# Per-head scale factors of the query/key normalisation: how they are formed on the Vector engine and spread over partitions by TensorE

A Trainium2 kernel in raw Bass, reviewed for correctness before it was run.

## The reference

~~~python
import jax, jax.numpy as jnp
from jax import lax
import numpy as np
D_MODEL = 1024
BATCH = 1
SEQ = 256
DEPTH = 2
GRID_W = 64
N_META = 16
HEAD_DIM = 64
N_Q_HEADS = D_MODEL // HEAD_DIM
N_KV_HEADS = 4
GROUP = N_Q_HEADS // N_KV_HEADS
QKV_WIDTH = (N_Q_HEADS + 2 * N_KV_HEADS) * HEAD_DIM
Q_BLOCK = 128
ROPE_AXIS = HEAD_DIM // 2
ROPE_THETA = 10000.0
D_RNN = D_MODEL
N_RG_BLOCKS = 4
RG_BW = D_RNN // N_RG_BLOCKS
CONV_W = 4
CONV_LEFT = 2
RG_C = 8.0
D_FF = 2816
N_ATTN = (DEPTH + 1) // 2
N_REC = DEPTH // 2
NORM_EPS = 1e-6
kernel_name = "hybrid_gqa_rglru_macaron_encoder"
def rms_norm(x, g):
    xf = x.astype(jnp.float32)
    y = xf * lax.rsqrt(jnp.mean(xf * xf, axis=-1, keepdims=True) + NORM_EPS)
    return (y * g.astype(jnp.float32)).astype(x.dtype)
def swiglu(x, w_in, w_out):
    h = x @ w_in
    return (jax.nn.silu(h[..., :D_FF]) * h[..., D_FF:]) @ w_out
def axial_rope_tables(n_tok):
    rows = n_tok // GRID_W
    row = jnp.repeat(jnp.arange(rows, dtype=jnp.float32), GRID_W)
    col = jnp.tile(jnp.arange(GRID_W, dtype=jnp.float32), rows)
    zeros = jnp.zeros((N_META,), jnp.float32)
    row = jnp.concatenate([zeros, row])
    col = jnp.concatenate([zeros, col])
    inv = 1.0 / (ROPE_THETA ** (jnp.arange(0, ROPE_AXIS, 2, dtype=jnp.float32) / ROPE_AXIS))
    theta = jnp.concatenate([row[:, None] * inv, col[:, None] * inv], axis=-1)
    return jnp.cos(theta), jnp.sin(theta)
def apply_rope(x, cos, sin):
    shape = (1, cos.shape[0]) + (1,) * (x.ndim - 3) + (ROPE_AXIS,)
    c = cos.reshape(shape).astype(x.dtype)
    s = sin.reshape(shape).astype(x.dtype)
    x1, x2 = x[..., :ROPE_AXIS], x[..., ROPE_AXIS:]
    return jnp.concatenate([x1 * c - x2 * s, x1 * s + x2 * c], axis=-1)
def attention_mixer(x, w_qkv, q_gain, k_gain, w_o, cos, sin):
    B, L, _ = x.shape
    qkv = x @ w_qkv
    q = qkv[..., :N_Q_HEADS * HEAD_DIM].reshape(B, L, N_KV_HEADS, GROUP, HEAD_DIM)
    k = qkv[..., N_Q_HEADS * HEAD_DIM:(N_Q_HEADS + N_KV_HEADS) * HEAD_DIM].reshape(B, L, N_KV_HEADS, HEAD_DIM)
    v = qkv[..., (N_Q_HEADS + N_KV_HEADS) * HEAD_DIM:].reshape(B, L, N_KV_HEADS, HEAD_DIM)
    q = apply_rope(rms_norm(q, q_gain), cos, sin) * (HEAD_DIM ** -0.5)
    k = apply_rope(rms_norm(k, k_gain), cos, sin)
    def attend(qb):
        s = jnp.einsum('bqhgd,bkhd->bhgqk', qb, k).astype(jnp.float32)
        p = jax.nn.softmax(s, axis=-1).astype(v.dtype)
        return jnp.einsum('bhgqk,bkhd->bqhgd', p, v)
    o_meta = attend(q[:, :N_META])
    n_real = L - N_META
    n_blk = n_real // Q_BLOCK
    qr = q[:, N_META:].reshape(B, n_blk, Q_BLOCK, N_KV_HEADS, GROUP, HEAD_DIM).swapaxes(0, 1)
    o_real = lax.map(attend, qr).swapaxes(0, 1).reshape(B, n_real, N_KV_HEADS, GROUP, HEAD_DIM)
    o = jnp.concatenate([o_meta, o_real], axis=1).reshape(B, L, N_Q_HEADS * HEAD_DIM)
    return o @ w_o
def _lin_combine(left, right):
    a1, b1 = left
    a2, b2 = right
    return a1 * a2, a2 * b1 + b2
def recurrent_mixer(x, w_in, conv_w, conv_b, gate_w, gate_b, lam, w_out):
    B, L, _ = x.shape
    u = x @ w_in
    gate = jax.nn.gelu(u[..., :D_RNN])
    xr = u[..., D_RNN:]
    xp = jnp.pad(xr, ((0, 0), (CONV_LEFT, CONV_W - 1 - CONV_LEFT), (0, 0)))
    xc = conv_b + sum(xp[:, j:j + L] * conv_w[j] for j in range(CONV_W))
    xb = xc.reshape(B, L, N_RG_BLOCKS, RG_BW)
    g = jnp.einsum('blhi,dghij->dgblhj', xb, gate_w).reshape(2, 2, B, L, D_RNN)
    g = jax.nn.sigmoid((g + gate_b[:, :, None, None, :]).astype(jnp.float32))
    r, i = g[:, 0], g[:, 1]
    log_a = -RG_C * r * jax.nn.softplus(-lam.astype(jnp.float32))[:, None, None, :]
    a = jnp.exp(log_a)
    b = jnp.sqrt(-jnp.expm1(2.0 * log_a)) * i * xc.astype(jnp.float32)[None]
    _, h_f = lax.associative_scan(_lin_combine, (a[0], b[0]), axis=1)
    _, h_b = lax.associative_scan(_lin_combine, (a[1], b[1]), axis=1, reverse=True)
    y = (h_f + h_b).astype(x.dtype) * gate
    return y @ w_out
def setup_inputs(seed: int = 0) -> dict:
    key = jax.random.key(seed)
    ks = jax.random.split(key, 20)
    nrm = lambda k, shape, fan_in: jax.random.normal(k, shape, jnp.float32) * (fan_in ** -0.5)
    a0 = jax.random.uniform(ks[14], (N_REC, 2, D_RNN), jnp.float32, 0.9, 0.999)
    return {
        "x": jax.random.normal(ks[0], (BATCH, SEQ, D_MODEL), jnp.float32),
        "meta_tokens": jax.random.normal(ks[1], (N_META, D_MODEL), jnp.float32),
        "norm_gains": 1.0 + 0.05 * jax.random.normal(ks[2], (DEPTH, 6, D_MODEL), jnp.float32),
        "ffn_w_in": nrm(ks[3], (DEPTH, 2, D_MODEL, 2 * D_FF), D_MODEL),
        "ffn_w_out": nrm(ks[4], (DEPTH, 2, D_FF, D_MODEL), D_FF),
        "attn_w_qkv": nrm(ks[5], (N_ATTN, D_MODEL, QKV_WIDTH), D_MODEL),
        "attn_q_gain": 1.0 + 0.05 * jax.random.normal(ks[6], (N_ATTN, HEAD_DIM), jnp.float32),
        "attn_k_gain": 1.0 + 0.05 * jax.random.normal(ks[7], (N_ATTN, HEAD_DIM), jnp.float32),
        "attn_w_o": nrm(ks[8], (N_ATTN, N_Q_HEADS * HEAD_DIM, D_MODEL), N_Q_HEADS * HEAD_DIM),
        "rec_w_in": nrm(ks[9], (N_REC, D_MODEL, 2 * D_RNN), D_MODEL),
        "rec_conv_w": nrm(ks[10], (N_REC, CONV_W, D_RNN), CONV_W),
        "rec_conv_b": 0.01 * jax.random.normal(ks[11], (N_REC, D_RNN), jnp.float32),
        "rec_gate_w": nrm(ks[12], (N_REC, 2, 2, N_RG_BLOCKS, RG_BW, RG_BW), RG_BW),
        "rec_gate_b": 0.01 * jax.random.normal(ks[13], (N_REC, 2, 2, D_RNN), jnp.float32),
        "rec_lambda": jnp.log(a0) - jnp.log1p(-a0),
        "rec_w_out": nrm(ks[15], (N_REC, D_RNN, D_MODEL), D_RNN),
    }
def reference(x, meta_tokens, norm_gains, ffn_w_in, ffn_w_out, attn_w_qkv, attn_q_gain,
              attn_k_gain, attn_w_o, rec_w_in, rec_conv_w, rec_conv_b, rec_gate_w,
              rec_gate_b, rec_lambda, rec_w_out):
    B, n_tok, _ = x.shape
    h = jnp.concatenate([jnp.broadcast_to(meta_tokens.astype(x.dtype)[None], (B, N_META, D_MODEL)), x], axis=1)
    cos, sin = axial_rope_tables(n_tok)
    for layer in range(DEPTH):
        g = norm_gains[layer]
        h = h + 0.5 * rms_norm(swiglu(rms_norm(h, g[0]), ffn_w_in[layer, 0], ffn_w_out[layer, 0]), g[1])
        hn = rms_norm(h, g[2])
        if layer % 2 == 0:
            j = layer // 2
            m = attention_mixer(hn, attn_w_qkv[j], attn_q_gain[j], attn_k_gain[j], attn_w_o[j], cos, sin)
        else:
            j = layer // 2
            m = recurrent_mixer(hn, rec_w_in[j], rec_conv_w[j], rec_conv_b[j], rec_gate_w[j],
                                rec_gate_b[j], rec_lambda[j], rec_w_out[j])
        h = h + rms_norm(m, g[3])
        h = h + 0.5 * rms_norm(swiglu(rms_norm(h, g[4]), ffn_w_in[layer, 1], ffn_w_out[layer, 1]), g[5])
    return h[:, N_META:]
_drawn_inputs = setup_inputs
def setup_inputs(seed=0):
    import zlib
    import numpy as np
    out = dict(_drawn_inputs(seed))
    spreads = {}
    factors = {'rec_conv_b': 4.296, 'rec_gate_b': 34.252}
    for name, (base, spread) in spreads.items():
        noise = np.random.default_rng([zlib.crc32(name.encode()), seed]).standard_normal(out[name].shape)
        drawn = base * np.exp(spread * noise) if base else spread * noise
        out[name] = __import__('jax').numpy.asarray(drawn.astype(out[name].dtype))
    for name, factor in factors.items():
        out[name] = (out[name] * factor).astype(out[name].dtype)
    return out
~~~

## The kernel before

This version passed the check below.

Parts that the change does not touch are left out, as marked.

~~~python
from contextlib import ExitStack
import numpy as np
import concourse.bass as bass
from concourse import mybir
ALU = mybir.AluOpType
ACT = mybir.ActivationFunctionType
F32 = mybir.dt.float32
F32R = mybir.dt.float32r
AX_X = mybir.AxisListType.X
P = 128
D = 1024
KC = D // P
SEQ = 256
META = 16
L = SEQ + META
FF = 2816
FC = FF // P
HD = 64
NKV = 4
GROUP = 4
QT_N = D // P
KT_N = NKV * HD // P
QKT = KT_N + QT_N
CONVW = 4
CONVL = 2
NB = 4
GRID_W = 64
THETA = 10000.0
EPS = 1e-6
WEIGHT_SLOTS = 4
UNIT_TILES = 16
OUT_K = (6, 6, 5, 5)
TOK = [(0, P), (P, P), (2 * P, L - 2 * P)]
KT = 96
KTOK = [0, KT, L - KT]
OVERLAP = 2 * KT - KTOK[2]
FFN_IN_UNITS = FC
FFN_OUT_UNITS = 4 * len(OUT_K)
FFN_UNITS = FFN_IN_UNITS + FFN_OUT_UNITS
U_QKV = FFN_UNITS
U_WO = U_QKV + 6
U_FFN = [0, U_WO + 4, U_WO + 4 + FFN_UNITS, 0]
U_REC = U_FFN[2] + FFN_UNITS
REC_ORDER = ["x0", "x1", "e0", "g0", "g1", "x2", "x3", "e1", "g2", "g3", "e2", "e3"]
U_ROUT = U_REC + len(REC_ORDER)
U_FFN[3] = U_ROUT + 4
UNITS = U_FFN[3] + FFN_UNITS
GAIN = lambda layer, i, c: (layer * 6 + i) * KC + c
V_CONVW, V_CONVB, V_GATEB, V_LAM, V_QG, V_KG = 0, 32, 40, 72, 88, 89
VB = 90
C_ID, C_ONES, C_BONES, C_ROT, C_COS, C_SIN = 0, P, P + 1, P + 3, 2 * P + 3, 2 * P + 3 + L
C_N = 2 * P + 3 + 2 * L
NPROJ = 6
TILES_S = 9
def shape_constants():
    c = np.zeros((P, C_N), np.float32)
    c[:, C_ID:C_ID + P] = np.eye(P)
    half = HD // 2
    for m in range(P):
        if m % HD < half:
            c[m + half, C_ROT + m] = -1.0
        else:
            c[m - half, C_ROT + m] = 1.0
    for half_tile in range(2):
        c[half_tile * HD:(half_tile + 1) * HD, C_BONES + half_tile] = 1.0 / HD
    c[:, C_ONES] = 1.0 / D
    inv = (np.float32(1.0) / (np.float32(THETA) ** (np.arange(0, half, 2, dtype=np.float32) / np.float32(half)))).astype(np.float32)
# ... lines 68 to 77 left out
def build(nc, x, meta, gains, ffn_in, ffn_out, w_qkv, q_gain, k_gain, w_o, rec_in, conv_w, conv_b,
          gate_w, gate_b, lam, rec_out, consts, out):
    ctx = ExitStack()
    with ctx:
        def sb(name, shape, dt=F32):
            return ctx.enter_context(nc.sbuf_tensor(name, shape, dt))
        def sem(name):
            return ctx.enter_context(nc.semaphore(name))
# ... lines 86 to 89 left out
        wl = sb("wl", [P, WEIGHT_SLOTS, UNIT_TILES * P], F32R)
        mg = sb("mg", [P, KC, L])
        cst = sb("cst", [P, C_N])
        vec_a = sb("vec_a", [P, 96])
# ... lines 94 to 101 left out
        r = sb("r", [P, L])
        rc_pre = sb("rc_pre", [KT, 3])
        rc_post = sb("rc_post", [KT, 3])
        rsq = sb("rsq", [KT, 3])
        hs = sb("hs", [KT, QKT, 3, 2])
        warm = sb("warm", [1, 2])
        small = sb("small", [P, 8, 16])
# ... lines 109 to 114 left out
        prow = sb("prow", [P, 4, L])
        with nc.sbuf_tensor("ah", [P, FC, L], F32R) as ah, nc.sbuf_tensor("al", [P, FC, L], F32R) as al:
            pass
        with nc.sbuf_tensor("tok_in", [P, 3, D], F32) as tok_in, nc.sbuf_tensor("vrow", [96, 2, P], F32) as vrow, \
                nc.sbuf_tensor("tok_out", [P, 2, D], F32) as tok_out:
            pass
        with nc.sbuf_tensor("qt", [P, QT_N, L], F32) as qt, nc.sbuf_tensor("kd", [P, NKV, L], F32) as kd, \
                nc.sbuf_tensor("vt", [KT, 3, NKV * HD], F32) as vt, nc.sbuf_tensor("pt", [KT, 2, 3, GROUP, L], F32) as pt:
            pass
        with nc.sbuf_tensor("xch", [P, 2, 2, L], F32R) as xch, nc.sbuf_tensor("xcl", [P, 2, 2, L], F32R) as xcl, \
                nc.sbuf_tensor("xc", [P, 2, 2, L], F32) as xc, nc.sbuf_tensor("gr", [P, 2, 2, 2, L], F32) as gr, \
                nc.sbuf_tensor("gi", [P, 2, 2, 2, L], F32) as gi, nc.sbuf_tensor("gw", [P, 2, 2, 2, L], F32) as gw, \
                nc.sbuf_tensor("gm", [P, 2, 2, 2, L], F32) as gm:
            pass
        ctx.enter_context(nc.sbuf_tensor("region", [P, 2 * FC * L], F32))
        bank = [ctx.enter_context(nc.psum_tensor(f"bank{i}", [P, 512], F32)) for i in range(8)]
        SUM_POST, SUM_PRE = bank[6], bank[7]
        SC = 384
        QSUM, ROTB, QSCALE = bank[5], bank[6], bank[7]
        S_BANK = (bank[0], bank[1], bank[6], bank[7])
        ident = cst[:, C_ID:C_ID + P]
        rotm = cst[:, C_ROT:C_ROT + P]
        head_mean_w = cst[:, C_BONES:C_BONES + 2]
        mean_w = cst[:, C_ONES:C_ONES + 1]
        cos = cst[:, C_COS:C_COS + L]
        sin = cst[:, C_SIN:C_SIN + L]
        qp, qs, qn, qc = tmp[:, 0:2, :], tmp[:, 2:4, :], tmp[:, 4:6, :], tmp[:, 6:8, :]
        hs_wide = mg[0:KT, :, :].rearrange("p k l -> p (k l)")[:, 0:2 * 3 * P].rearrange("p (b c g o) -> p b c g o", b=2, c=3, g=2)
        gp, sl, up, aa = qp, qs, qn, qc
        ys = tmp
        s_in, s_vec = sem("gains_landed"), sem("vectors_landed")
        table_loaded, warm_set = sem("table_loaded"), sem("warm_set")
        s_rope = sem("rotary_tables_landed")
        s_xin = sem("tokens_landed")
        landed = [sem(f"landed{i}") for i in range(WEIGHT_SLOTS)]
        wh_ready, w_ready, out_unit_used = sem("wh_ready"), sem("w_ready"), sem("out_unit_used")
        vecs_t, x_trans = sem("vecs_transposed"), sem("x_transposed")
        lam_a, lam_v = sem("lambda_act"), sem("lambda_dve")
        h_ready, xh_ready, x_ready = sem("h_ready"), sem("xh_ready"), sem("x_ready")
        hsq_ready, hacc_step, pre_sum, pre_root, rc_ready, r_spread, r_ready = (sem(n) for n in (
            "hsq_ready", "hacc_step", "pre_sum", "pre_root", "rc_ready", "r_spread", "r_ready"))
        gu_done, gate_scaled, silu_done, up_scaled, a_full, ah_ready, a_ready = (sem(n) for n in (
            "gu_done", "gate_scaled", "silu_done", "up_scaled", "a_full", "ah_ready", "a_ready"))
        proj_done, sq_ready, mg_ready, acc_step, post_sum, post_root, rt_ready, rt_spread, mg_scaled = (sem(n) for n in (
            "proj_done", "sq_ready", "mg_ready", "acc_step", "post_sum", "post_root", "rt_ready", "rt_spread", "mg_scaled"))
        qk_done, q_squared, q_gained, q_sum, q_step, q_root, q_rot, q_cos, q_sin, q_roped, q_spread, q_final = (sem(n) for n in (
            "qk_done", "q_squared", "q_gained", "q_sum", "q_step", "q_root", "q_rot", "q_cos", "q_sin", "q_roped", "q_spread", "q_final"))
        v_done, rsq_ready, v_ready, k_dup = (sem(n) for n in ("v_done", "rsq_ready", "v_ready", "k_dup"))
        s_done, nmax_ready, p_exp, p_inv, p_norm, t_done, pt_ready, pv_done, oh_ready, o_ready = (sem(n) for n in (
            "s_done", "nmax_ready", "p_exp", "p_inv", "p_norm", "t_done", "pt_ready", "pv_done", "oh_ready", "o_ready"))
        xr_done, pad_zero, xr_scaled, conv_step, xch_ready, xcl_ready = (sem(n) for n in (
            "xr_done", "pad_zero", "xr_scaled", "conv_step", "xch_ready", "xcl_ready"))
        g_done, sig_done, exp_done, tanh_done, rec_step, root_done, ix_done, b_done, scan_done, ysum_done = (sem(n) for n in (
            "g_done", "sig_done", "exp_done", "tanh_done", "rec_step", "root_done", "ix_done", "b_done", "scan_done", "ysum_done"))
        e_done, e_scaled, gelu_done, y_full, yh_ready, y_ready = (sem(n) for n in (
# ... lines 170 to 185 left out
        FFN_OF_PROJ = {0: 0, 2: 1, 3: 2, 5: 3}
        X_OF_FFN = (0, 2, 3, 5)
        PRE_GAIN = [(0, 0), (0, 2), (0, 4), (1, 0), (1, 2), (1, 4)]
        POST_GAIN = [(0, 1), (0, 3), (0, 5), (1, 1), (1, 3), (1, 5)]
        PROJ_BANKS = {n: ((4, 5), (0, 1), (0, 1), (2, 3)) if n in FFN_OF_PROJ else ((0, 1), (2, 3), (4, 5), (0, 1)) for n in range(NPROJ)}
        PROJ_T0 = [META if n >= 4 else 0 for n in range(NPROJ)]
        FFN_T0 = [0, 0, 0, META]
        ACC = 8
        def turned_tile(a):
            j, t = divmod(a, TILES_S)
            src = bank[2 + a % 2][0:KT, 0:3 * P]
            if t == 0:
                return pt[:, j % 2, :, :, 2 * P:L], src.rearrange("p (c g q) -> p c g q", c=3, g=GROUP)[:, :, :, 16:32]
# ... lines 199 to 202 left out
        REC_BANKS = {"x0": bank[0:2], "x1": bank[2:4], "e0": bank[4:6], "x2": bank[2:4], "x3": bank[4:6],
                     "e1": bank[2:4], "e2": bank[4:6], "e3": bank[2:4]}
        GATE_BANKS = (bank[0], bank[1], bank[6], bank[7])
        block = ctx.enter_context(nc.Block())
        @block.sync
        def _(sp):
            def load(u, it, kn, src):
                if u >= WEIGHT_SLOTS:
                    sp.wait_ge(w_ready, u - WEIGHT_SLOTS + 1 + WEIGHT_SLOTS * it)
                dst = raw[:, slot(u), 0:kn * 256].rearrange("p (k c) -> p k c", k=kn)
                sp.dma_start(dst, src).then_inc(landed[slot(u)], 16)
            def ffn(n):
                u0 = U_FFN[n]
# ... lines 216 to 228 left out
                with sp.Fori(0, 4) as it:
                    k0 = 0
                    for j, kn in enumerate(OUT_K):
                        load(u0 + FFN_IN_UNITS + j, it, kn, vout[:, k0:k0 + kn, bass.ds(256 * it, 256)])
                        k0 += kn
            def vectors():
# ... lines 235 to 238 left out
                for row, gain in ((V_QG, q_gain), (V_KG, k_gain)):
                    sp.dma_start(vrow[row:row + 1, 1, :].rearrange("a (n p) -> a n p", n=2),
                                 gain.rearrange("(a b p) -> a b p", a=1, b=1).broadcast_to([1, 2, HD])).then_inc(s_vec, 16)
                sp.dma_start(cst[:, C_ROT:C_N], consts[:, C_ROT:C_N]).then_inc(s_rope, 16)
            sp.dma_start(tok_in[META:P, 0, :], x[0:P - META, :]).then_inc(s_xin, 16)
# ... lines 244 to 246 left out
            v = w_qkv.rearrange("(k p) c -> p k c", p=P)
            for j, c0 in enumerate((1024, 1280, 0, 256, 512, 768)):
                load(U_QKV + j, 0, KC, v[:, :, c0:c0 + 256])
            v = w_o.rearrange("(k p) c -> p k c", p=P)
# ... lines 251 to 254 left out
            v = rec_in.rearrange("(k p) c -> p k c", p=P)
            for j, what in enumerate(REC_ORDER):
                n, u = int(what[1]), U_REC + j
                if what[0] == "g":
                    sp.wait_ge(w_ready, u - WEIGHT_SLOTS + 1)
                    dst = raw[:, slot(u), :].rearrange("p (g k c) -> p g k c", g=4, k=2)
                    for g in range(4):
                        sp.dma_start(dst[:, g], gate_w[g // 2, g % 2, n].rearrange("(k p) c -> p k c", p=P)).then_inc(landed[slot(u)], 16)
                else:
                    c0 = (D if what[0] == "x" else 0) + 256 * n
# ... lines 265 to 268 left out
            ffn(3)
            for half in range(2):
                cols = slice(D // 2 * half, D // 2 * (half + 1))
                for t in range(2):
                    sp.wait_ge(out_copied[t], half + 1)
                    sp.dma_start(out[t * P:(t + 1) * P, cols], tok_out[:, t, cols]).then_inc(s_out, 16)
            sp.wait_ge(s_out, 16 * 4)
        @block.tensor
        def _(pe):
            def product(dst, u, tile, mh, ml, first, last):
                a = wh[:, slot(u), tile * P:(tile + 1) * P]
                b = wl[:, slot(u), tile * P:(tile + 1) * P]
                pe.matmul(dst, b, mh, start=first, stop=False)
                pe.matmul(dst, a, ml, start=False, stop=False)
                return pe.matmul(dst, a, mh, start=False, stop=last)
            def keep_warm(products, dst):
                for _ in range(products):
                    pe.matmul(dst[:, 0:P], ident, ident, start=True, stop=True)
            def chunk(tiles, k, norm, t0):
                pe.wait_ge(xh_ready, KC * norm + k + 1)
                for dst, u, tile in tiles:
                    a, b = (v[:, slot(u), tile * P:(tile + 1) * P] for v in (wh, wl))
                    pe.matmul(dst, b, xh[:, k, t0:L], start=k == 0, stop=False)
                    pe.matmul(dst, a, xh[:, k, t0:L], start=False, stop=False)
                pe.wait_ge(x_ready, KC * norm + k + 1)
                return [pe.matmul(dst, wh[:, slot(u), tile * P:(tile + 1) * P], xl[:, k, t0:L], start=False, stop=k == KC - 1)
                        for dst, u, tile in tiles]
            def spread(dst, cols):
                for c, a in enumerate(KTOK):
                    last = pe.matmul(dst[:, a:a + KT], cols[:, c:c + 1].broadcast_to([KT, P]), ident[0:KT, 0:KT], start=True, stop=True)
                return last
            def mean_of_h(n):
                pe.wait_ge(hacc_step, 8 * n + 8)
                for c, a in enumerate(KTOK):
                    last = pe.matmul(SUM_PRE[0:KT, SC + c:SC + c + 1], hacc[:, a:a + KT], mean_w, start=True, stop=True)
                last.then_inc(pre_sum, 1)
            def spread_r(n):
                pe.wait_ge(rc_ready, n + 1)
                spread(SUM_PRE, rc_pre).then_inc(r_spread, 1)
            def ffn(n):
                u0, f0, x0, t0, pj = U_FFN[n], n * FC, X_OF_FFN[n] * KC, FFN_T0[n], X_OF_FFN[n]
                tiles = [[(bank[ffn_banks(m)[part]][:, t0:L], u0 + part, m) for m in range(2)] for part in range(2)]
                for step in ([tiles[0] + tiles[1]] if n else tiles):
                    pe.wait_ge(w_ready, step[-1][1] + 1)
                    for k in range(KC):
                        last = chunk([(dst, u, 2 * k + m) for dst, u, m in step], k, X_OF_FFN[n], t0)
                for m in range(2):
                    last[-2 + m].then_inc(gu_done, 1)
                mean_of_h(X_OF_FFN[n])
                if n == 0:
                    pe.wait_ge(s_vec, 16 * 6)
                    pe.transpose(bank[6][:, 0:VB], vrow[0:VB, 1, :], ident[0:VB, 0:VB]).then_inc(vecs_t, 1)
                def mtile(u, it, m, banks, f, before):
                    if before is not None:
                        pe.wait_ge(up_scaled, before + 1 + WEIGHT_SLOTS * it)
                    for part in range(2):
                        if m == 0:
# ... lines 326 to 345 left out
                def group(g, it, banks, check):
                    k0 = 0
                    for j, kn in enumerate(OUT_K):
                        pe.wait_ge(w_ready, v0 + 4 * g + j + 1 + WEIGHT_SLOTS * it)
                        for m in range(2):
# ... lines 351 to 364 left out
                with pe.Fori(0, 2) as it:
                    group(1, it, PROJ_BANKS[pj][1], True)
                group(3, 0, PROJ_BANKS[pj][3], False)
                mean_of_projection(pj)
            def mean_of_projection(pj):
                first = True
                for ready, value, squares in ((acc_step, ACC * pj + ACC, acc[:, :]),
                                              (sq_ready, 8 * pj + 7, sqb[:, 0, :]), (sq_ready, 8 * pj + 8, sqb[:, 1, :])):
                    pe.wait_ge(ready, value)
                    for c, a in enumerate(KTOK):
                        last = pe.matmul(SUM_POST[0:KT, SC + c:SC + c + 1], squares[:, a:a + KT], mean_w,
                                         start=first, stop=value == 8 * pj + 8, skip_group_check=True)
                        first = False
                last.then_inc(post_sum, 1)
                keep_warm(3, bank[5])
                pe.wait_ge(rt_ready, pj + 1)
                spread(SUM_POST, rc_post).then_inc(rt_spread, 1)
                keep_warm(6, bank[5])
            def projection(pj, u0, ready, step, part):
                t0 = PROJ_T0[pj]
                for g in range(4):
                    pe.wait_ge(w_ready, u0 + g + 1)
                    order = [(k, m) for k in range(KC) for m in range(2)] if g == 0 else [(k, m) for m in range(2) for k in range(KC)]
                    for k, m in order:
# ... lines 389 to 392 left out
                        last = product(bank[PROJ_BANKS[pj][g][m]][:, t0:L], u0 + g, 2 * k + m,
                                       part(True, k)[:, t0:L], part(False, k)[:, t0:L], k == 0, k == KC - 1)
                        if k == KC - 1:
                            last.then_inc(proj_done, 1)
                mean_of_projection(pj)
            def attention():
                pe.wait_ge(w_ready, U_QKV + 2)
                for k in range(KC):
                    pe.wait_ge(x_ready, KC + k + 1)
                    for m in range(KT_N):
                        last = product(bank[m][:, 0:L], U_QKV, 2 * k + m, xh[:, k, :], xl[:, k, :], k == 0, k == KC - 1)
                        if k == KC - 1:
                            last.then_inc(qk_done, 1)
                    for c, a in enumerate(KTOK):
                        dst = bank[2 + c][0:KT, 0:NKV * HD]
                        wv_h = wh[:, slot(U_QKV + 1), k * 256:(k + 1) * 256]
                        wv_l = wl[:, slot(U_QKV + 1), k * 256:(k + 1) * 256]
                        pe.matmul(dst, xl[:, k, a:a + KT], wv_h, start=k == 0, stop=False)
                        pe.matmul(dst, xh[:, k, a:a + KT], wv_l, start=False, stop=False)
                        last = pe.matmul(dst, xh[:, k, a:a + KT], wv_h, start=False, stop=k == KC - 1)
                last.then_inc(v_done, 1)
                mean_of_h(1)
                def head_means(t):
                    pe.wait_ge(q_squared, t + 1)
                    if t:
                        pe.wait_ge(q_step, 3 * t - 2)
                    for c, a in enumerate(KTOK):
                        last = pe.matmul(QSUM[0:KT, 2 * c:2 * c + 2], qs[:, t % 2, a:a + KT], head_mean_w, start=True, stop=True)
                    last.then_inc(q_sum, 1)
                def rotate(t):
                    pe.wait_ge(q_gained, t + 1)
                    if t:
                        pe.wait_ge(q_sin, t)
                    pe.matmul(ROTB[:, 0:L], rotm, qp[:, t % 2, :], start=True, stop=True).then_inc(q_rot, 1)
                def spread_scale(t):
                    pe.wait_ge(q_step, 3 * t + 3)
                    if t:
                        pe.wait_ge(q_final, t)
                    for c, a in enumerate(KTOK):
                        last = pe.matmul(QSCALE[:, a:a + KT], hs_wide[:, t % 2, c].rearrange("p g o -> p (g o)"), ident[0:KT, 0:KT],
                                         start=True, stop=True)
                    last.then_inc(q_spread, 1)
                pe.wait_ge(s_rope, 16)
                for t in range(KT_N, QKT):
                    if t % 2 == 0:
                        pe.wait_ge(w_ready, U_QKV + 2 + (t - KT_N) // 2 + 1)
                    pe.wait_ge(q_gained, t - 1)
                    for k in range(KC):
                        last = product(bank[t % 2][:, 0:L], U_QKV + 2 + (t - KT_N) // 2, 2 * k + t % 2,
                                       xh[:, k, :], xl[:, k, :], k == 0, k == KC - 1)
                        if t == KT_N and k == 3:
                            spread_r(1)
                    last.then_inc(qk_done, 1)
                    if t == KT_N:
                        head_means(0)
                        rotate(0)
                    head_means(t - 1)
                    rotate(t - 1)
                    spread_scale(t - 2)
                def scores(a):
                    j, t = divmod(a, TILES_S)
                    dst = S_BANK[a % 4]
                    if a >= 4:
                        pe.wait_ge(p_exp, a - 3)
                    if t == 0:
                        pe.wait_ge(q_final, KT_N + 2 * j + 2)
                        for g in range(GROUP):
                            o = HD * (g % 2)
                            last = pe.matmul(dst[32 * g:32 * g + 32, 0:L], qt[o:o + HD, 2 * j + g // 2, L - 32:L],
                                             kd[o:o + HD, j, :], start=True, stop=True)
                    else:
                        g, half = divmod(t - 1, 2)
                        o = HD * (g % 2)
                        last = pe.matmul(dst[:, 0:L], qt[o:o + HD, 2 * j + g // 2, P * half:P * half + P],
                                         kd[o:o + HD, j, :], start=True, stop=True)
                    last.then_inc(s_done, 1)
                def turned(a):
                    pe.wait_ge(pt_ready, a + 1)
                def turn(a):
                    pe.wait_ge(p_norm, a + 1)
                    if a >= 2:
                        turned(a - 2)
                    for c, k0 in enumerate(KTOK):
                        last = pe.transpose(bank[2 + a % 2][0:KT, c * P:(c + 1) * P], prow[:, a % 4, k0:k0 + KT], ident)
                    last.then_inc(t_done, 1)
                def weigh(j, g):
# ... lines 479 to 483 left out
                    if pair >= 2 and g % 2 == 0:
                        pe.wait_ge(o_ready, pair - 1)
                    o = HD * (g % 2)
                    for c in range(3):
                        last = pe.matmul(bank[4 + pair % 2][o:o + HD, 0:L], vt[:, c, HD * j:HD * j + HD],
                                         pt[:, j % 2, c, g, :], start=c == 0, stop=c == 2)
                    if g % 2:
# ... lines 491 to 511 left out
            def recurrent():
# ... lines 513 to 520 left out
                mean_of_h(4)
                for j, what in enumerate(REC_ORDER[2:], 2):
                    n, u = int(what[1]), U_REC + j
                    if what == "g0":
# ... lines 525 to 548 left out
            pe.wait_ge(s_in, 16 * 2)
            pe.transpose(bank[4][:, 0:96], vrow[:, 0, :], ident[0:96, 0:96]).then_inc(vecs_t, 1)
            pe.wait_ge(s_xin, 64)
            for c in range(KC):
                if c >= 4:
                    pe.wait_ge(h_ready, c - 3)
                elif c == 0:
                    pe.wait_ge(vec_ready, 2)
                for t, (a, n) in enumerate(TOK):
                    last = pe.transpose(bank[4 + c % 4][:, a:a + n], tok_in[0:n, t, c * P:(c + 1) * P], ident[0:n, 0:n])
                last.then_inc(x_trans, 1)
            keep_warm(16, bank[0])
# ... lines 561 to 570 left out
            for c in range(KC):
                pe.wait_ge(h_ready, 6 * KC + c + 1)
                for t in range(2):
                    last = pe.transpose(bank[2 * t + c // 4][:, (c % 4) * P:(c % 4 + 1) * P],
                                        h[:, c, META + t * P:META + (t + 1) * P], ident)
                    if c % 4 == 3:
                        last.then_inc(out_t, 1)
        @block.scalar
        def _(act):
# ... lines 580 to 598 left out
            def root_of_h(n):
                act.wait_ge(pre_sum, n + 1)
                act.activation(rc_pre[:, :], SUM_PRE[0:KT, SC:SC + 3], ACT.Sqrt, bias=EPS).then_inc(pre_root, 1)
            def square_tile(pj, m, b, it=0):
                t0 = PROJ_T0[pj]
# ... lines 604 to 608 left out
                if isinstance(it, int):
                    act.activation(mg[:, m, t0:L], bank[b][:, t0:L], ACT.Copy, scale=gains_of[:, g:g + 1]).then_inc(mg_ready, 1)
                else:
                    act.activation(mg[:, bass.ds(2 * it + m, 1), t0:L].rearrange("p a l -> p (a l)"), bank[b][:, t0:L],
                                   ACT.Copy, scale=gains_of[:, bass.ds(2 * it + g, 1)]).then_inc(mg_ready, 1)
            def root_of_projection(pj):
                act.wait_ge(post_sum, pj + 1)
                act.activation(rc_post[:, :], SUM_POST[0:KT, SC:SC + 3], ACT.Sqrt, bias=EPS).then_inc(post_root, 1)
            loads = [0]
            def load_table(func):
# ... lines 619 to 691 left out
            def attention():
# ... lines 693 to 702 left out
                def root(t):
                    act.wait_ge(q_step, 3 * t + 1)
                    v = hs[:, t].rearrange("p c g -> p (c g)")
                    act.activation(v, v, ACT.Sqrt, bias=EPS).then_inc(q_root, 1)
                squared(0)
# ... lines 708 to 730 left out
                def place(a):
# ... lines 732 to 734 left out
                    dst, src = turned_tile(a)
                    act.activation(dst, src, ACT.Copy).then_inc(pt_ready, 1)
                def out_high(pair):
                    act.wait_ge(pv_done, pair + 1)
# ... lines 739 to 752 left out
            def recurrent():
# ... lines 754 to 764 left out
                def gates(n, d):
                    for o in range(8 * n + 4 * d, 8 * n + 4 * d + 4):
                        g, i = o % 8 // 2, o % 2
                        act.wait_ge(g_done, o + 1)
                        if n >= 2 and o % 8 == 0:
                            act.wait_ge(scan_done, 4 * n - 4)
                        dst = (gr, gi)[g % 2][:, n % 2, d, i, :]
                        v = V_GATEB + g * KC + 2 * n + i
                        act.activation(dst, GATE_BANKS[o % 4][:, 0:L], ACT.Sigmoid, bias=vec_b[:, v:v + 1]).then_inc(sig_done, 1)
                def exponents(n, d):
                    act.wait_ge(sig_done, 8 * n + 4 * d + 4)
# ... lines 776 to 786 left out
                def gelu(n):
                    act.wait_ge(e_scaled, 2 * n + 2)
                    v = mg[:, 2 * n:2 * n + 2, PROJ_T0[4]:L]
                    act.activation(v, v, ACT.Gelu_apprx_tanh).then_inc(gelu_done, 1)
                def y_high(n):
# ... lines 792 to 863 left out
            high(3, 0)
            ffn(0, True)
            make_x(1)
            high(U_FFN[0] + FFN_UNITS + 3, 0)
# ... lines 868 to 870 left out
            high(U_WO + 3 + 4, 0)
            ffn(1, True)
            make_x(3)
            high(U_FFN[1] + FFN_UNITS + 3, 0)
            ffn(2, True)
            make_x(4)
            recurrent()
# ... lines 878 to 885 left out
        def _(dve):
# ... lines 887 to 896 left out
            def rc_of_h(n):
                dve.wait_ge(pre_root, n + 1)
                dve.reciprocal(rc_pre[:, :], rc_pre[:, :]).then_inc(rc_ready, 1)
            def r_of_h(n):
                rc_of_h(n)
# ... lines 902 to 911 left out
            def residual(pj):
# ... lines 913 to 917 left out
                def scale(c):
                    dve.tensor_tensor(mg[:, c, t0:L], mg[:, c, t0:L], SUM_POST[:, t0:L], ALU.mult).then_inc(mg_scaled, 1)
                def add(c):
                    dve.wait_ge(mg_scaled, 8 * pj + c + 1)
                    dve.tensor_tensor(h[:, c, t0:L], h[:, c, t0:L], mg[:, c, t0:L], ALU.add).then_inc(h_ready, 1)
                if n < NPROJ:
                    for c in range(KC):
# ... lines 925 to 997 left out
                        add_squares(pj, 2 * g, it)
                        add_squares(pj, 2 * g + 1, it)
                        next_unit(g, 3, it)
                group(0)
                if n == 0:
                    dve.wait_ge(vec_ready, 3)
                    softplus()
                with dve.Fori(0, 2) as it:
                    group(1, it)
                group(3)
                residual(pj)
            def projection(pj, u0):
                for g in range(4):
                    if g < 3:
                        add_squares(pj, 2 * g)
                        add_squares(pj, 2 * g + 1)
                        low(u0 + g + 4, 0)
                residual(pj)
            def attention():
                def head_root_in(t):
                    dve.wait_ge(q_sum, t + 1)
                    dve.tensor_tensor(hs[:, t], QSUM[0:KT, 0:6].rearrange("p (c g) -> p c g", g=2),
                                      rsq[:, :].rearrange("p (c o) -> p c o", o=1).broadcast_to([KT, 3, 2]), ALU.mult).then_inc(q_step, 1)
                def head_factor(t):
                    dve.wait_ge(q_root, t + 1)
                    dve.reciprocal(hs[:, t], hs[:, t]).then_inc(q_step, 1)
                    dve.wait_ge(q_step, 3 * t + 2)
                    if t >= 2:
                        dve.wait_ge(q_spread, t - 1)
                    dve.tensor_tensor(hs_wide[:, t % 2], hs[:, t].rearrange("p c (g o) -> p c g o", o=1).broadcast_to([KT, 3, 2, HD]),
                                      rc_pre[:, :].rearrange("p (c g o) -> p c g o", g=1, o=1).broadcast_to([KT, 3, 2, HD]),
                                      ALU.mult).then_inc(q_step, 1)
                def times_sin(t):
                    dve.wait_ge(q_rot, t + 1)
                    if t >= 2:
                        dve.wait_ge(q_roped, t - 1)
                    dve.tensor_tensor(pad[:, t % 2, 0:L], ROTB[:, 0:L], sin, ALU.mult).then_inc(q_sin, 1)
                def final(t):
                    dve.wait_ge(q_roped, t + 1)
                    dve.wait_ge(q_spread, t + 1)
                    if t < KT_N:
                        dve.tensor_tensor(kd[:, 2 * t, :], qn[:, t % 2, :], QSCALE[:, 0:L], ALU.mult)
                        dve.tensor_tensor(kd[:, 2 * t + 1, :], qn[:, t % 2, :], QSCALE[:, 0:L], ALU.mult).then_inc(q_final, 1)
                    else:
                        dve.tensor_tensor(qt[:, t - KT_N, :], qn[:, t % 2, :], QSCALE[:, 0:L], ALU.mult).then_inc(q_final, 1)
                rc_of_h(1)
                dve.wait_ge(rc_ready, 2)
                dve.tensor_tensor(rsq[:, :], rc_pre[:, :], rc_pre[:, :], ALU.mult).then_inc(rsq_ready, 1)
                dve.wait_ge(v_done, 1)
                for c in range(3):
                    dve.tensor_scalar(vt[:, c, :], bank[2 + c][0:KT, 0:NKV * HD], rc_pre[:, c:c + 1], None, ALU.mult).then_inc(v_ready, 1)
                dve.wait_ge(v_ready, 3)
                dve.memset(vt[0:OVERLAP, 2, :], 0.0).then_inc(v_ready, 1)
                dve.wait_ge(rsq_ready, 1)
                head_root_in(0)
                times_sin(0)
                for t in range(KT_N, QKT):
                    head_factor(t - 2)
# ... lines 1056 to 1068 left out
                def maximum(a):
                    dve.wait_ge(s_done, a + 1)
                    dve.tensor_reduce(nmax[:, a:a + 1], S_BANK[a % 4][:, 0:L], AX_X, ALU.max, negate=True).then_inc(nmax_ready, 1)
                def normalise(a):
                    dve.wait_ge(p_exp, a + 1)
# ... lines 1074 to 1091 left out
            def recurrent():
# ... lines 1093 to 1099 left out
                def e_part(n):
                    for i in range(2):
                        m, t = 2 * n + i, slice(PROJ_T0[4], L)
                        dve.wait_ge(e_done, m + 1)
                        dve.tensor_tensor(mg[:, m, t], REC_BANKS["e%d" % n][i][:, t], r[:, t], ALU.mult).then_inc(e_scaled, 1)
                def split_next(what):
                    low(U_REC + REC_ORDER.index(what) + WEIGHT_SLOTS, 0)
# ... lines 1107 to 1200 left out
                dve.wait_ge(y_full, last)
                dve.tensor_tensor(ys[:, s, t], ys[:, s, t], mg[:, s, t], ALU.mult).then_inc(y_full, 1)
                y_low(2)
                y_low(3)
# ... lines 1205 to 1207 left out
            def softplus():
# ... lines 1209 to 1226 left out
                link(dve.tensor_scalar(c8[:, :, :].rearrange("p d c -> p (d c)"), m0, -8.0, None, ALU.mult))
                link(dve.tensor_scalar(qg[:, 0:1], vec_b[:, V_QG:V_QG + 1], HD ** -0.5, None, ALU.mult))
                link(dve.tensor_copy(qg[:, 1:2], vec_b[:, V_KG:V_KG + 1]))
            dve.memset(warm[:, :], 1.0).then_inc(warm_set, 1)
# ... lines 1231 to 1244 left out
            low(3, 0)
            ffn(0, True)
            low(U_FFN[0] + FFN_UNITS + 3, 0)
            clear_sum()
# ... lines 1249 to 1251 left out
            clear_sum()
            ffn(1, True)
            low(U_FFN[1] + FFN_UNITS + 3, 0)
            clear_sum()
            ffn(2, True)
            clear_sum()
            dve.memset(pad[:, :, 0:CONVL], 0.0).then_inc(pad_zero, 1)
# ... lines 1259 to 1268 left out
        def _(pool):
# ... lines 1270 to 1280 left out
            def rotary():
# ... lines 1282 to 1294 left out
                for t in range(1, QKT):
                    times_cos(t)
                    roped(t - 1)
                    if t == KT_N + 1:
                        pool.wait_ge(q_final, KT_N)
                        pool.dma_start(kd[HD:P, 0:NKV:2, :], kd[0:HD, 0:NKV:2, :]).then_inc(k_dup, 16)
                        pool.dma_start(kd[0:HD, 1:NKV:2, :], kd[HD:P, 1:NKV:2, :]).then_inc(k_dup, 16)
                roped(QKT - 1)
            def recurrent():
# ... lines 1304 to 1320 left out
                def y_gated(n):
                    pool.wait_ge(gelu_done, n + 1)
                    pool.wait_ge(ysum_done, n + 1)
                    s, t = slice(2 * n, 2 * n + 2), slice(PROJ_T0[4], L)
                    pool.tensor_tensor(ys[:, s, t], ys[:, s, t], mg[:, s, t], ALU.mult).then_inc(y_full, 1)
                conv_low(0)
                conv_low(1)
# ... lines 1328 to 1352 left out
_INS = ["x", "meta_tokens", "norm_gains", "ffn_w_in", "ffn_w_out", "attn_w_qkv", "attn_q_gain", "attn_k_gain",
        "attn_w_o", "rec_w_in", "rec_conv_w", "rec_conv_b", "rec_gate_w", "rec_gate_b", "rec_lambda", "rec_w_out"]
_LAYERED = _INS[5:]
_OUT = (1, SEQ, D)
def kernel(**inputs):
# ... lines 1358 to 1361 left out
    for name in _INS:
        a = np.ascontiguousarray(inputs[name])
        arrays[f"in_{name}"] = a
        ap = nc.dram_tensor(f"in_{name}", a.shape, mybir.dt.from_np(a.dtype), kind="ExternalInput").ap()
        args.append(ap[0] if name == "x" or name in _LAYERED else ap)
    arrays["in_consts"] = shape_constants()
    args.append(nc.dram_tensor("in_consts", (P, C_N), F32, kind="ExternalInput").ap())
    out = nc.dram_tensor("out_0", _OUT, F32, kind="ExternalOutput").ap()
# ... lines 1370 to 1373 left out
~~~

## The change

The factor that normalises each query or key head (reciprocal root of the head mean, times the pre-norm factor) was expanded 64-fold by the Vector engine into a scratch view of `mg` before TensorE transposed it across partitions. The new version keeps the factor as six numbers per token row in `hs[:, t]`, multiplied in place by `rc_pre`. TensorE does the 64-fold expansion itself, through a zero-step stationary operand. `spread` gains a `heads` argument so that one helper serves the token norms and the per-head scales, and the double-buffered `hs_wide` and its reuse wait go away.

~~~diff
--- before.py
+++ after.py
@@ -138,9 +138,8 @@
         mean_w = cst[:, C_ONES:C_ONES + 1]
         cos = cst[:, C_COS:C_COS + L]
         sin = cst[:, C_SIN:C_SIN + L]
         qp, qs, qn, qc = tmp[:, 0:2, :], tmp[:, 2:4, :], tmp[:, 4:6, :], tmp[:, 6:8, :]
-        hs_wide = mg[0:KT, :, :].rearrange("p k l -> p (k l)")[:, 0:2 * 3 * P].rearrange("p (b c g o) -> p b c g o", b=2, c=3, g=2)
         gp, sl, up, aa = qp, qs, qn, qc
         ys = tmp
         s_in, s_vec = sem("gains_landed"), sem("vectors_landed")
         table_loaded, warm_set = sem("table_loaded"), sem("warm_set")
@@ -292,11 +291,14 @@
                     pe.matmul(dst, a, xh[:, k, t0:L], start=False, stop=False)
                 pe.wait_ge(x_ready, KC * norm + k + 1)
                 return [pe.matmul(dst, wh[:, slot(u), tile * P:(tile + 1) * P], xl[:, k, t0:L], start=False, stop=k == KC - 1)
                         for dst, u, tile in tiles]
-            def spread(dst, cols):
+            def spread(dst, cols, heads=1):
+                size = P // heads
                 for c, a in enumerate(KTOK):
-                    last = pe.matmul(dst[:, a:a + KT], cols[:, c:c + 1].broadcast_to([KT, P]), ident[0:KT, 0:KT], start=True, stop=True)
+                    for g in range(heads):
+                        w = cols[:, heads * c + g:heads * c + g + 1].broadcast_to([KT, size])
+                        last = pe.matmul(dst[g * size:(g + 1) * size, a:a + KT], w, ident[0:KT, 0:KT], start=True, stop=True)
                 return last
             def mean_of_h(n):
                 pe.wait_ge(hacc_step, 8 * n + 8)
                 for c, a in enumerate(KTOK):
@@ -427,12 +429,9 @@
                 def spread_scale(t):
                     pe.wait_ge(q_step, 3 * t + 3)
                     if t:
                         pe.wait_ge(q_final, t)
-                    for c, a in enumerate(KTOK):
-                        last = pe.matmul(QSCALE[:, a:a + KT], hs_wide[:, t % 2, c].rearrange("p g o -> p (g o)"), ident[0:KT, 0:KT],
-                                         start=True, stop=True)
-                    last.then_inc(q_spread, 1)
+                    spread(QSCALE, hs[:, t].rearrange("p c g -> p (c g)"), 2).then_inc(q_spread, 1)
                 pe.wait_ge(s_rope, 16)
                 for t in range(KT_N, QKT):
                     if t % 2 == 0:
                         pe.wait_ge(w_ready, U_QKV + 2 + (t - KT_N) // 2 + 1)
@@ -1021,12 +1020,9 @@
                 def head_factor(t):
                     dve.wait_ge(q_root, t + 1)
                     dve.reciprocal(hs[:, t], hs[:, t]).then_inc(q_step, 1)
                     dve.wait_ge(q_step, 3 * t + 2)
-                    if t >= 2:
-                        dve.wait_ge(q_spread, t - 1)
-                    dve.tensor_tensor(hs_wide[:, t % 2], hs[:, t].rearrange("p c (g o) -> p c g o", o=1).broadcast_to([KT, 3, 2, HD]),
-                                      rc_pre[:, :].rearrange("p (c g o) -> p c g o", g=1, o=1).broadcast_to([KT, 3, 2, HD]),
+                    dve.tensor_tensor(hs[:, t], hs[:, t], rc_pre[:, :].rearrange("p (c o) -> p c o", o=1).broadcast_to([KT, 3, 2]),
                                       ALU.mult).then_inc(q_step, 1)
                 def times_sin(t):
                     dve.wait_ge(q_rot, t + 1)
                     if t >= 2:
~~~

## The check

The check is the build for the chip, then a run in the instruction-level simulator with its race detector on. The run must end, and the outputs must be finite and agree with the reference within bounds. The ways it can end:

A. it passes
B. a data race: two accesses to the same memory (SBUF, PSUM or DRAM) that nothing orders, a PSUM bank conflict among them
C. a semaphore race: a wait that different increments can meet, or an increment or clear that is not ordered with a wait and can change what the wait sees
D. deadlock or hang: instructions wait on each other for ever, whether the build finds the cycle, the simulator stops, or the run times out
E. NaN or inf turns up in an output or on the way
F. wrong values: finite, but they differ from the reference by more than the check allows
G. a read of memory that was never written or still holds another tile's data, or an access out of bounds
H. the build refuses the kernel: no space, an operand or instruction that the hardware rules do not allow, or a check of the builder such as low-precision accumulation
I. the chip stops the program with an error

## The review, before the run

**Ordering on `hs[:, t]`, the buffer that changes role.** Its writers and readers form one chain.
- DVE `head_root_in(t)` writes it and brings `q_step` to 3t+1.
- ACT `root(t)` waits `q_step, 3 * t + 1`, rewrites it and increments `q_root`.
- DVE waits `q_root, t + 1`, and the reciprocal brings `q_step` to 3t+2.
- DVE waits `dve.wait_ge(q_step, 3 * t + 2)`, and the in-place multiply brings it to 3t+3.
- TensorE, the new reader, waits `pe.wait_ge(q_step, 3 * t + 3)`.

The multiply reads what the reciprocal wrote on the same engine, and the kept wait covers that. `q_step` still gets three increments per `t`, all from DVE, so no threshold moves.

**The removed wait.** `if t >= 2: dve.wait_ge(q_spread, t - 1)` protected the two-slot `hs_wide[:, t % 2]` from being overwritten while TensorE read it. `hs` is `[KT, QKT, 3, 2]`, with a separate 6-element slice for each of the ten `t`. Nothing shown writes `hs[:, t]` after the multiply, so no reuse hazard remains. While TensorE reads slice `t`, DVE or ACT can at most be writing slice `t+1`, at different bytes.

The wait could also have ordered something else transitively. The `QSCALE` hazards keep their own waits. `final(t)` waits `q_spread, t + 1` before it reads bank 7, and `spread_scale(t)` waits `q_final, t` before overwriting it. `QSUM`, `ROTB` and `pad` keep theirs too (`q_sum`/`q_step`, `q_rot`/`q_sin`, `q_roped`).

**`q_spread` count.** `spread` returns its last matmul (c=2, g=1), which carries the single increment. There is still one per `t`. The Trainium skill's TensorE page says matmuls complete in program order, so the other five have landed by then.

**PSUM coverage.** For each c in columns 0–95, 96–191 and 176–271, g=0 writes partitions 0–63 and g=1 writes 64–127. All 128 × 272 elements read by `final` are written. Columns 176–191 are written twice with the same token's value, as before.

Every matmul is `start=True, stop=True`, so nothing accumulates. According to the skill's PSUM page, a starting matmul clears bits, not data, and only in the quadrants it writes. Two halves of one bank are therefore safe.

**Matmul legality.** K=96, M=64, fp32, output at partition 0 or 64 is the shape `weigh` already uses (`vt[:, c, HD*j:HD*j+HD]` into `bank[...][o:o+HD]`). The zero-step stationary operand is already used by `spread(SUM_PRE, rc_pre)`. Odd element offsets into `cols` also occurred there (c=1). Both operands are F32.

**Indices.** `hs[:, t].rearrange("p c g -> p (c g)")` gives `[96, 6]`, and column `heads * c + g` = 2c+g is chunk c, head g. `C_BONES + half_tile` makes head 0 partitions 0–63 and head 1 partitions 64–127, matching `g * size` with size 64. With `heads=1` the loop reduces exactly to the old one, so the token-norm callers are unchanged.

**DVE operand shapes.** `rc_pre` as `[96,3,1]` broadcast to `[96,3,2]` is the pattern `head_root_in` uses with `rsq`. Both SBUF inputs start at partition 0, so they are in the same quadrant. The exact in-place elementwise form is safe.

**Numerics and uninitialised data.** The same fp32 product is formed once rather than 64 times, then multiplied by the identity. All 96 rows and six columns of `hs[:, t]` are written from `QSUM[0:KT, 0:6]`. The root has `bias=EPS`, so the reciprocal is finite.

**`mg`.** It loses a scratch use, which only removes constraints. The definition and both visible uses of `hs_wide` are gone. A use in the omitted lines would break the build, but nothing suggests one.

**Least trusted place:** the dropped `q_spread` wait, because part of the DVE loop (lines 1056–1068) is not shown. Per-`t` storage and the independent bank-7 waits close it.

Chances: A 94%, B 2%, C 0.5%, D 0.5%, E 0.5%, F 1%, G 0.5%, H 1%, I 0%.

Forecast: A

## The result

The version passed the check.

## Why

The riskiest step was dropping `dve.wait_ge(q_spread, t - 1)`. It guarded the two-slot `hs_wide[:, t % 2]`: the Vector engine must not refill a slot that TensorE is still reading. The new operand is `hs[:, t]`, from `hs = sb("hs", [KT, QKT, 3, 2])`. QKT is 2 + 8 = 10, so each `t` has its own six columns, and no slot is refilled within the pass.

The dropped wait was also already implied for most `t`. In trip T of `for t in range(KT_N, QKT)`, TensorE issues `head_means(T-1)`, then `rotate(T-1)`, then `spread_scale(T-2)`.

So `spread_scale(t-2)` sits in trip t and `head_means(t)` in trip t+1. The Vector engine reaches `head_factor(t)` only through `q_sum, t + 1`, `head_root_in(t)`, `root(t)` and `q_root, t + 1`.

For t = 2 to 8 that chain starts behind the spread of t-2, provided matmuls complete in order. `head_means(9)` lies in lines left out, so this second argument stops there. The first needs no such help.

The new read is ordered by `pe.wait_ge(q_step, 3 * t + 3)`. The three increments per `t` are `head_root_in`, the reciprocal and the in-place multiply. Had the multiply lost its `.then_inc(q_step, 1)`, `spread_scale(0)` would wait for 3 while only 2 had come from `t` = 0. Had TensorE waited for a threshold of only 3t+2, it could have read the reciprocal before or during the `rc_pre` multiply.

The kept `dve.wait_ge(q_step, 3 * t + 2)` orders the reciprocal before the multiply on the same engine.

The column choice `cols[:, heads * c + g:heads * c + g + 1]` matches `"p c g -> p (c g)"`: chunk 1, head 1 is column 3. With the old index `c`, every block but chunk 0, head 0 would have taken a finite factor from the wrong column, because columns 0 to 2 mix chunks 0 and 1.

Coverage holds because g = 0 writes partitions 0–63 and g = 1 writes 64–127. Chunks at 0, 96 and 176 cover all 272 columns. Each of the six matmuls has `start=True`. If only the g = 0 matmul had started a group, partitions 64–127 could have accumulated onto an earlier `t`, since a start clears only the quadrants it writes.

Bank 7 keeps its two waits: `q_final, t` before it is overwritten and `q_spread, t + 1` before `final(t)` reads it. The increment sits on the last of six matmuls, so `q_spread` still rises by one per `t`.

The passing run shows that the whole version builds, ends without a reported race and matches the reference. None of the slips above was run. No timing is shown, so it is open whether six narrow matmuls per `t` in place of three, against a much smaller Vector multiply, are a gain.

## On a chip

The Trainium skill's page "TensorE: Matmul & The Clock Gate" says that MATMULs start and end in program order, which supports one increment on the last of the six matmuls. Nothing shown measures an fp32 matmul with a zero-step stationary operand on a chip, nor its rounding there, though the code before the change already used such an operand in `spread(SUM_PRE, rc_pre)`.

## The review in hindsight

The forecast was right. The deciding step was asking what the removed `q_spread` wait had protected, and finding that its two-slot buffer was gone while `hs` has a separate slice for each `t`. Recounting `q_step` at three per `t` and checking the 2c+g index closed two other ways to fail.

One statement was asserted rather than derived: "While TensorE reads slice `t`, DVE or ACT can at most be writing slice `t+1`". It is true for the trips in view. `head_means(t+2)` is issued one trip after `spread_scale(t)`, so `head_root_in(t+2)` cannot start earlier. Counting that out would also have shown that the removed wait was already implied there, a stronger answer to the place the review trusted least.

## What to carry to other kernels

When a wait is removed together with a buffer, name the reuse it guarded, then check that the replacement storage is never refilled while it is read, or that another chain already orders the two. Recount each semaphore's increments per trip when an operation is replaced, even if the thresholds stay as they were. When one wide matmul is split into several over partition halves, give each half that lies in 32-partition quadrants of its own its own start flag, check that the halves cover every element read later, and put the single increment on the last one.
